# A change to a kernel

A Trainium2 kernel in raw Bass. Each change is traced through the code before it is run; then its result is given, and at the end why.

## The inputs

From the reference program:

~~~python
D_MODEL = 2048
BATCH = 1
SEQ = 256
DEPTH = 1
DEC_BATCH = 1
DEC_SEQ = 256
PAST_LEN = 128
HEAD_DIM = 128
NA_HEADS = 8
GQA_Q_HEADS = 8
GQA_KV_HEADS = 2
GRID_W = 64
NA_ROWS_MAX = 8
NA_COLS = 16
NA_QCOL_BLOCK = 16
NA_KCOL_BLOCK = NA_QCOL_BLOCK + NA_COLS
Q_BLOCK = 128
ROPE_THETA = 10000.0
PLE_DIM = 256
D_FF = -(-8 * D_MODEL // (3 * 256)) * 256
RMS_EPS = 1e-6
NEG_INF = -1e30
NA_WIDTH = NA_HEADS * HEAD_DIM
GQA_Q_WIDTH = GQA_Q_HEADS * HEAD_DIM
GQA_KV_WIDTH = GQA_KV_HEADS * HEAD_DIM
IN_COLS = 3 * NA_WIDTH + GQA_Q_WIDTH + 2 * GQA_KV_WIDTH + 2 * D_MODEL
kernel_name = "hybrid_natten_gqa_sandwich_encoder"
_drawn_inputs = setup_inputs
def setup_inputs(seed: int = 0) -> dict:
    key = jax.random.key(seed)
    ks = jax.random.split(key, 24)
    f32 = jnp.float32
    def w(k, shape, fan_in):
        return jax.random.normal(k, shape, f32) * fan_in ** -0.5
    def gain(k, shape):
        return 1.0 + 0.1 * jax.random.normal(k, shape, f32)
    return {
        "x_prompt": jax.random.normal(ks[0], (BATCH, SEQ, D_MODEL), f32),
        "x_sample": jax.random.normal(ks[1], (DEC_BATCH, DEC_SEQ, D_MODEL), f32),
        "p_prompt": jax.random.normal(ks[2], (DEPTH, BATCH, SEQ, PLE_DIM), f32),
        "p_sample": jax.random.normal(ks[3], (DEPTH, DEC_BATCH, DEC_SEQ, PLE_DIM), f32),
        "g_pre_mix": gain(ks[4], (DEPTH, D_MODEL)),
        "w_in": w(ks[5], (DEPTH, D_MODEL, IN_COLS), D_MODEL),
        "rpb": 0.1 * jax.random.normal(ks[6], (DEPTH, NA_HEADS, 2 * NA_ROWS_MAX - 1, 2 * NA_COLS - 1), f32),
        "g_q": gain(ks[7], (DEPTH, HEAD_DIM)),
        "g_k": gain(ks[8], (DEPTH, HEAD_DIM)),
        "w_branch_a": w(ks[9], (DEPTH, NA_WIDTH, D_MODEL), NA_WIDTH),
        "w_branch_b": w(ks[10], (DEPTH, GQA_Q_WIDTH, D_MODEL), GQA_Q_WIDTH),
        "w_out": w(ks[11], (DEPTH, D_MODEL, D_MODEL), D_MODEL),
        "g_post_mix": gain(ks[12], (DEPTH, D_MODEL)),
        "g_pre_ffn": gain(ks[13], (DEPTH, D_MODEL)),
        "w_ffn_in": w(ks[14], (DEPTH, D_MODEL, 2 * D_FF), D_MODEL),
        "w_ffn_out": w(ks[15], (DEPTH, D_FF, D_MODEL), D_FF),
        "g_post_ffn": gain(ks[16], (DEPTH, D_MODEL)),
        "w_ple": w(ks[17], (DEPTH, PLE_DIM, D_MODEL), PLE_DIM),
        "w_ple_gate": w(ks[18], (DEPTH, D_MODEL, D_MODEL), D_MODEL),
        "g_ple": gain(ks[19], (DEPTH, D_MODEL)),
    }
def setup_inputs(seed=0):
    import zlib
    import numpy as np
    out = dict(_drawn_inputs(seed))
    spreads = {}
    factors = {}
    for name, (base, spread) in spreads.items():
        noise = np.random.default_rng([zlib.crc32(name.encode()), seed]).standard_normal(out[name].shape)
        drawn = base * np.exp(spread * noise) if base else spread * noise
        out[name] = __import__('jax').numpy.asarray(drawn.astype(out[name].dtype))
    for name, factor in factors.items():
        out[name] = (out[name] * factor).astype(out[name].dtype)
    return out
~~~

## The kernel

This version passes the check below. Parts that the changes do not touch are left out, as marked.

~~~python
from contextlib import ExitStack
import numpy as np
import concourse.bass as bass
from concourse import mybir
F32 = mybir.dt.float32
F32R = mybir.dt.float32r
ALU = mybir.AluOpType
ACT = mybir.ActivationFunctionType
AX_X = mybir.AxisListType.X
P = 128
T = 512
GROUPS = 2
S = T // GROUPS
TT = T // P
D = 2048
KT = D // P
DH = 128
HEADS = 8
KV = 2
PER_KV = HEADS // KV
GRID = 64
NA_COLS = 16
NA_ROWS_MAX = 8
# ... lines 24 to 28 left out
EPS = 1e-6
SCALE = DH ** -0.5
NEG = -1e30
HALF = 8
PADC = 128
# ... lines 34 to 40 left out
GATE_UNITS = 4
# ... lines 42 to 58 left out
NORM_FFN_IN = 1 + KV * (1 + PER_KV)
MIX, FFN, PLE_N = range(3)
G_PRE, G_POST, G_FFN, G_PFFN, G_PLE = range(5)
B_SCORE, B_PT, B_NORM, B_MISC = 2, 4, 6, 7
GATE_BANKS = (6, 5, 4, 3)
B_X_NORM = 7
FB = D // T
# ... lines 66 to 71 left out
B_H_NORM = 5
D_BANKS = (6, 7) * 8
def plain(n):
    if not isinstance(n, int):
        return n - SKIP_GATES
    return n - SKIP if n >= N_FO else n - SKIP_GATES if n >= N_ATT else n
def w_in_order():
    order = [first + m for m in (0, 1) for first in (T_GA, T_GB)]
    order += [first + m for m in range(GATE_UNITS, KT) for first in (T_GA, T_GB)]
# ... lines 81 to 85 left out
ATT_TILES = 2 * (GATE_UNITS // 2 + GATE_PAIRS)
END_TILES = ATT_TILES + KV * GROUP_UNITS
BLOCK_ENDS = tuple(plain(n) for n in (*(N_OUT + 4 * f + 3 for f in range(FB)), N_EMBED_B - 1,
                                      *(N_PLE + 4 * f + 3 for f in range(FB))))
def out_unit_list():
    return [(c, k0, kn, fb, kq) for c, (k0, kn) in enumerate(FO_CHUNKS) for fb in range(FB) for kq in range(kn // 4)]
OUT_LIST = out_unit_list()
# ... lines 93 to 99 stand in the diff
SUM_AT = {1: 1, 3: 2, 4: 3, 6: 4}
LAST_READ = (1, 5, 1, 3, 4, 6, 7)
def shape_constants():
    half = DH // 2
# ... lines 104 to 121 left out
    first = np.clip(qc - NA_COLS // 2, 0, GRID - NA_COLS)
# ... lines 123 to 125 left out
def build(nc, xT, x_tok, pT, gains, gain_rows, gains_qk, w_in, rpb, w_branch_a, w_branch_b, w_out, w_ffn_in, w_ffn_out,
          w_ple, w_ple_gate, rope_cos, rope_sin, rope_rot, flip, col_mask, ident, y):
    ctx = ExitStack()
    with ctx:
        KB = 1024
        R_X = 16512
        R_Q = R_X + 64 * KB
        R_O = R_Q + 64 * KB
        R_W = R_O + 32 * KB
        R_S = R_W + 40 * KB
        def at(name, off, shape, dt=F32):
            return nc.alloc_sbuf_tensor_at(name, shape, dt, offset=off)
        act_hi = at("act_hi", R_X, [P, KT, T], F32R)
        act_lo = at("act_lo", R_X + 32 * KB, [P, KT, T], F32R)
# ... lines 140 to 155 left out
        vb_tok_lo = at("vb_tok_lo", R_Q + 56 * KB, [P, TT, DH], F32R)
        va_tok_lo = at("va_tok_lo", R_Q + 58 * KB, [P, TT, DH], F32R)
        rope_c = at("rope_c", R_Q + 60 * KB, [P, T])
# ... lines 159 to 166 stand in the diff
        probs_T_lo = at("probs_T_lo", R_Q + 48 * KB, [P, GROUPS, 2, S], F32R)
        rot_f = at("rot_f", R_Q + 54 * KB, [P, P])
        rot_t = at("rot_t", R_Q + 54 * KB + 512, [P, P], F32R)
        gate_out = at("gate_out", R_Q + 60 * KB, [P, 2, T])
# ... lines 171 to 177 stand in the diff
        head_f = at("head_f", R_O, [P, KT, T])
        gate_in = at("gate_in", R_O, [P, 2, 2, T])
        mix_a = at("mix_a", R_O + 8 * KB, [P, T])
# ... lines 181 to 187 left out
        d1 = at("d1", R_Q, [P, HALF, 2, S], F32R)
        t2 = at("t2", R_Q + 16 * KB, [P, HALF, 2, S], F32R)
        d2 = at("d2", R_Q + 32 * KB, [P, HALF, 2, S], F32R)
# ... lines 191 to 213 left out
        w_raw = at("w_raw", R_W, [P, 2, HALF, P])
        w_hi = at("w_hi", R_W + 8 * KB, [P, 4, HALF, P], F32R)
        w_lo = at("w_lo", R_W + 24 * KB, [P, 4, HALF, P], F32R)
# ... lines 217 to 224 left out
        sq_sum = at("sq_sum", R_S + 3 * KB, [P, T])
        junk = at("junk", R_S + 3 * KB, [P, T])
        diag = at("diag", R_S + 5 * KB, [P, TT, P])
        g_t = at("g_t", R_S + 7 * KB, [P, 5, KT])
# ... lines 229 to 231 left out
        var = at("var", tiny + 64, [P, TT])
# ... lines 233 to 241 left out
        ssq_h = at("ssq_h", tiny + 512, [P, TT])
        eps_h = at("eps_h", tiny + 544, [P, TT])
        bank = ctx.enter_context(nc.psum_tensor("bank", [P, 8, T], F32))
# ... lines 245 to 249 left out
        def sem(name):
            return ctx.enter_context(nc.semaphore(name))
        def wait_block(engine, i, t):
            if t < TT - 1:
                engine.wait_ge(block_done, (TT - 1) * i + t + 1)
            else:
                engine.wait_ge(unit_done, BLOCK_ENDS[i] + 1)
        raw_landed = [sem("raw_landed0"), sem("raw_landed1")]
        hi_ready = sem("hi_ready")
        lo_ready = sem("lo_ready")
        unit_done = sem("unit_done")
        unit_read = sem("unit_read")
        x_landed = [sem(f"x_landed{i}") for i in range(5)]
# ... lines 263 to 266 left out
        ones_set = sem("ones_set")
# ... lines 268 to 270 left out
        pad_stored = sem("pad_stored")
        table_landed = sem("table_landed")
        flipped = sem("flipped")
# ... lines 274 to 282 stand in the diff
        norm_var = sem("norm_var")
        norm_root = sem("norm_root")
        norm_diag = sem("norm_diag")
# ... lines 286 to 390 left out
        x_tok_v = x_tok.rearrange("(t p) (f c) -> p t f c", p=P, c=T)
# ... lines 392 to 394 left out
        def _(sp):
            def fetch(n, half, src, shape=None):
                sp.wait_ge(lo_ready, 2 * n + half + 1)
                dst = w_raw[:, half] if shape is None else w_raw[:, half].rearrange("p s c -> p (s c)").rearrange(
                    "p (k c) -> p k c", k=shape)
                sp.dma_start(dst, src).then_inc(raw_landed[half], 16)
            def fetch_tile(n, w, tile):
                for half in range(2):
                    sp.wait_ge(lo_ready, 2 * n + half + 1)
                    sp.dma_start(w_raw[:, half].rearrange("p k c -> p (k c)"),
                                 w[bass.ds(tile, 1), half].rearrange("a p c -> p (a c)")).then_inc(raw_landed[half], 16)
            def fetch_pair(w, g, u, p, q, h, free):
                order = (0, 2, 3, 1) if q == 1 and free else (0, 2, 1, 3)
                for kind in order:
                    half, tile, last_op = kind % 2, (g, g, u, u)[kind], (5, 5, 4, 6)[kind]
                    if free is None:
                        sp.wait_ge(lo_ready, p * PRODUCTS + (h + 3 + last_op - 2 * PRODUCTS))
                    else:
                        free(kind)
# ... lines 414 to 426 stand in the diff
                if kind == 3:
                    sp.wait_ge(lo_ready, H_GATES + 2)
                if kind == 1:
                    sp.wait_ge(d_lo_ready, 16)
            for p in range(GATE_PAIRS):
                fetch_pair(w_in, GATE_UNITS + 2 * p, GATE_UNITS + 2 * p + 1, p, p % 4, H_GATES,
                           (free_of_x, free_of_x_odd)[p] if p < 2 else None)
            last_gate_ops = (GATE_PAIRS - 1) * PRODUCTS
            sp.wait_ge(lo_ready, last_gate_ops + (H_GATES + 2))
            for i in range(2):
                sp.dma_start(x_back[i][:], x_v[:, 4 * i:4 * i + 4, S:]).then_inc(x_landed[0], 16)
            fetch_tile(N_ATT, w_in, ATT_TILES)
# ... lines 439 to 447 left out
            sp.wait_ge(pad_stored, 16)
            rows = 2 * NA_ROWS_MAX - 1
            for h in range(HEADS):
                for rl in range(2):
                    first = (h * rows + NA_ROWS_MAX - 1 - 2 - rl) * PADC
                    sp.dma_start(bias_flipped[rl * GRID:(rl + 1) * GRID, h],
                                 bass.AP(pad_dram, first, [[1, GRID], [PADC, E_ROWS], [1, GRID]])).then_inc(
# ... lines 455 to 469 left out
            for slot in range(2):
                sp.wait_ge(gate_stored[slot], 8 * (2 * GATE_UNITS + GATE_PAIRS))
# ... lines 472 to 475 left out
            with sp.Fori(1, KT // 2) as i:
                for slot in range(2):
# ... lines 478 to 480 left out
                    sp.wait_ge(unit_read, plain(n))
# ... lines 482 to 503 left out
            def fetch_out(j):
                _, k0, _, fb, kq = OUT_LIST[j]
# ... lines 506 to 546 left out
            for j in range(FT):
                c, _, _, fb, kq = OUT_LIST[j]
# ... lines 549 to 556 left out
                if j == 14:
                    sp.wait_ge(unit_done, plain(N_FO + 12))
                if 14 <= j < 17:
                    fetch_hidden(2, j - 14, j - 13)
                if j == 26:
                    sp.wait_ge(unit_done, plain(N_FO + 24))
                if 26 <= j < 28:
                    fetch_hidden(3, j - 26, j - 25)
                if j == 38:
                    sp.wait_ge(unit_done, plain(N_FO + 36))
# ... lines 567 to 576 left out
            sp.wait_ge(unit_done, plain(N_EMBED_B) + 1)
# ... lines 578 to 590 left out
        def _(pool):
            def root(q):
                pool.wait_ge(norm_var, q + 1)
                nc.gpsimd.tensor_tensor(rs[:], var[:], minus_half[:], ALU.pow).then_inc(norm_root, 1)
# ... lines 595 to 605 stand in the diff
                root(q)
            def root_t(which, t0, t1, count):
                pool.wait_ge(nat_var, count)
# ... lines 609 to 612 left out
            root_t(FFN, 0, TT, 2)
            for t in range(TT):
                root_t(PLE_N, t, t + 1, 3 + t)
        @block.scalar
        def _(act):
            def split_hi(n, par, half, free=True):
                act.wait_ge(raw_landed[half], 16 * plain(n) + 16)
                nc.scalar.copy(w_hi[:, 2 * par + half], w_raw[:, half]).then_inc(hi_ready, 1)
            def next_hi(n, par):
                act.wait_ge(unit_done, plain(n) + 1)
                for half in range(2):
                    split_hi(n + 2, par, half)
            act.dma_start(g_t[:], gains).then_inc(gains_landed, 16)
            act.dma_start(gqk_t[:], gains_qk).then_inc(gains_landed, 16)
            act.wait_ge(pad_set, 1)
            act.dma_start(rpb_pad[:, 48:48 + 2 * NA_COLS - 1], rpb).then_inc(rpb_landed, 16)
            act.wait_ge(ones_set, 2)
            nc.scalar.copy(psum_p[:, 0], minus_half[:]).then_inc(warmed, 1)
            act.wait_ge(warmed, 1)
            act.wait_ge(gains_landed, 32)
            def x_hi(k):
                for i, (first, _) in enumerate(X_PARTS):
                    if k == first:
# ... lines 636 to 659 stand in the diff
                if w == 12:
                    act.wait_ge(unit_done, GATE_UNITS)
                ks = slice(2 * g, 2 * g + 2)
                src = d3_f[g // 2][:, 2 * (g % 2):2 * (g % 2) + 2] if o == 3 else d_f[o][:, ks]
                dst = act_hi[:, ks, S:] if o == 3 else (d1, t2, d2)[o][:, ks, 0]
                nc.scalar.copy(dst, src).then_inc(d_hi_ready, 1)
# ... lines 666 to 668 left out
            def product_high(p, q, j, h):
# ... lines 670 to 674 left out
                src = w_sum if kind is None else w_four[par][kind]
                nc.scalar.copy(w_hi[:, (h + PRODUCTS * q + j) % 4], src).then_inc(hi_ready, 1)
            def store_pair(p, slot):
                act.wait_ge(pair_out, p + 1)
# ... lines 679 to 689 stand in the diff
            product_high(0, 0, 0, H_GATES)
            product_high(0, 0, 1, H_GATES)
            for w in range(8, 12):
                diff_high(w)
            act.wait_ge(unit_done, 4)
# ... lines 695 to 698 left out
            for p in range(GATE_PAIRS):
                for j in range(PRODUCTS):
                    act.wait_ge(op_done, p * PRODUCTS + j + 1)
                    if j == 0:
                        nc.scalar.copy(first_product[:], bank[:, 0, 0:S]).then_inc(first_kept, 1)
# ... lines 704 to 712 left out
            act.wait_ge(x_landed[0], 48)
            for k in range(HALF):
                nc.scalar.activation(act_hi[:, k, S:], x_back[k // 4][:, k % 4], ACT.Identity,
                                     scale=g_t[:, G_PRE, k:k + 1]).then_inc(x_hi_ready, 1)
            store_pair(GATE_PAIRS - 1, (GATE_PAIRS - 1) % 2)
            act.wait_ge(const_landed, 48)
            nc.scalar.copy(rot_t[:], rot_f[:]).then_inc(rot_ready, 1)
            def head_norm_inputs(n, g):
                act.wait_ge(unit_read, plain(n) + 2)
                nc.scalar.activation(qk_sq[:], qk_raw[:], ACT.Square).then_inc(qk_sq_ready, 1)
                nc.scalar.activation(qk_hi[:], qk_raw[:], ACT.Identity,
                                     scale=gqk_t[:, g:g + 1]).then_inc(qk_hi_ready, 1)
            def rope_high(e, dst):
                act.wait_ge(rope_done, e + 1)
                nc.scalar.copy(dst[:], rope_c[:]).then_inc(rope_hi_ready, 1)
            def na_high(n, dst):
                act.wait_ge(unit_read, plain(n) + 2)
                nc.scalar.copy(dst[:], qkv_f[:]).then_inc(na_hi_ready, 1)
            def exps(ready, value, src, which, scale, done):
                act.wait_ge(ready, value)
                for t in range(TT):
                    ins = nc.scalar.activation(probs[:, t], src[:, t], ACT.Exp, bias=neg_top[:, which, t:t + 1],
                                               scale=scale, accum_out=psum_p[:, which, t:t + 1])
                    ins.then_inc(done, 1)
            def evacuate_pT(ready, value, done):
                act.wait_ge(ready, value)
                for g in range(GROUPS):
                    nc.scalar.copy(probs_T_hi[:, g].rearrange("p a b -> p (a b)"), bank[:, B_PT + g]).then_inc(done, 1)
            def store_gate(n, slot, m, which):
                act.wait_ge(unit_read, plain(n) + 2)
                act.dma_start(gate_dram.ap()[m, which], gate_out[:, slot]).then_inc(gate_stored[slot], 16)
            scores = bank[:, B_SCORE:B_SCORE + 2].rearrange("p g (q s) -> p (g q) s", q=2)
            def turned_values(hd):
                act.wait_ge(va_turned, hd + 1)
                nc.scalar.copy(va_tok_hi[:].rearrange("p a b -> p (a b)"), bank[:, B_NORM]).then_inc(va_hi_ready, 1)
# ... lines 748 to 806 left out
            def square_sum(src, which, t, fb):
                if which or fb or t:
                    act.wait_ge(squared, (which * FB + fb) * TT + t)
                nc.scalar.activation(junk[:], src, ACT.Square,
                                     accum_out=ssq[:, which, t, fb:fb + 1]).then_inc(squared, 1)
# ... lines 812 to 833 left out
            def high(which, k, banks):
                act.wait_ge(turned_h, which * KT + k + 1)
                src = bank[:, banks[k % len(banks)]]
                if which == 0:
                    nc.scalar.activation(act_hi[:, k], src, ACT.Identity,
                                         scale=g_t[:, G_FFN, k:k + 1]).then_inc(resid_hi_ready, 1)
                else:
                    nc.scalar.copy(act_hi[:, k], src).then_inc(resid_hi_ready, 1)
            def square_h(t):
# ... lines 843 to 845 left out
                nc.scalar.activation(sums[:, 0].rearrange("p f c -> p (f c)"),
                                     resid[:, t].rearrange("p f c -> p (f c)"), ACT.Square,
                                     accum_out=ssq_h[:, t:t + 1]).then_inc(h_squared, 1)
# ... lines 849 to 920 left out
            def seven(p0, first=False, last=False):
                for q in range(4):
# ... lines 923 to 942 left out
                    nc.scalar.copy(hid_st[:, q % 2, 0], gu[:].rearrange("p a t -> p (a t)")).then_inc(hid_hi_ready, 1)
# ... lines 944 to 948 left out
            for j, (c, _, _, fb, kq) in enumerate(OUT_LIST):
# ... lines 950 to 956 left out
                if j == 38:
                    act.wait_ge(p_landed, 32)
                    nc.scalar.copy(p_hi[:], p_f[:]).then_inc(p_hi_ready, 1)
# ... lines 960 to 964 left out
            for k in range(KT):
                high(1, k, TURN_B_BANKS)
                if k == 2:
                    act.wait_ge(unit_done, plain(N_EMBED_B) + 1)
# ... lines 969 to 995 left out
        def _(dve):
            def split_lo(n, par, half):
                dve.wait_ge(hi_ready, 2 * n + half + 1)
                nc.vector.tensor_tensor(w_lo[:, 2 * par + half], w_raw[:, half],
                                        w_hi[:, 2 * par + half].bitcast(F32), ALU.subtract).then_inc(lo_ready, 1)
            def next_lo(n, par):
# ... lines 1002 to 1008 stand in the diff
                dve.wait_ge(norm_root, q + 1)
                if not first:
                    dve.wait_ge(norm_spread, q)
                nc.vector.tensor_tensor(diag[:], ident_t[:].unsqueeze(1).to_broadcast([P, TT, P]),
                                        rs[:].unsqueeze(2).to_broadcast([P, TT, P]), ALU.mult).then_inc(norm_diag, 1)
            def evacuate(n, par, dst):
                dve.wait_ge(unit_done, plain(n) + 1)
                nc.vector.tensor_tensor(dst, bank[:, par], rstd[:], ALU.mult).then_inc(unit_read, 1)
            nc.vector.memset(top[:], 0.0).then_inc(lo_ready, 1)
            nc.vector.memset(neg_top[:], 0.0).then_inc(lo_ready, 1)
            nc.vector.memset(inv_p[:], 0.0).then_inc(unit_read, 1)
            dve.wait_ge(gains_landed, 32)
            def x_lo(k):
# ... lines 1022 to 1046 stand in the diff
                    dve.wait_ge(flipped, i + 1)
                    nc.vector.tensor_tensor(
                        bias[:].rearrange("p h e c -> p (h e) c")[:, 8 * i:8 * i + 8],
                        bank[:, B_SCORE + i % 4].rearrange("p (a c) -> p a c", c=GRID),
                        mask_t[:].unsqueeze(1).to_broadcast([P, 8, GRID]), ALU.add).then_inc(bias_read, 1)
            x00, x01, x10, x11 = x_f[:, :HALF, :S], x_f[:, :HALF, S:], x_f[:, HALF:, :S], x_f[:, HALF:, S:]
            def difference(o):
                first, second, third = d_f
                dve.wait_ge(x_hi_ready, KT + (KT if o else HALF))
                if o == 0:
                    ins = nc.vector.tensor_tensor(first, x00, x01, ALU.subtract)
                elif o == 1:
                    dve.wait_ge(nat_d, 1)
                    ins = nc.vector.scalar_tensor_tensor(second, x11, -1.0, first, ALU.mult, ALU.subtract)
                elif o == 2:
                    ins = nc.vector.tensor_tensor(third, x11, x01, ALU.subtract)
                else:
                    dve.wait_ge(nat_d, 3)
                    for half in range(2):
                        ins = nc.vector.scalar_tensor_tensor(d3_f[half][:], second[:, 4 * half:4 * half + 4], -1.0,
                                                             x10[:, 4 * half:4 * half + 4], ALU.mult, ALU.subtract)
                ins.then_inc(nat_d, 1)
            def diff_low(w):
                o, g = divmod(w, 4)
                dve.wait_ge(d_hi_ready, w + 1)
                if w == 0:
                    dve.wait_ge(nat_d, 4)
                ks = slice(2 * g, 2 * g + 2)
                src = d3_f[g // 2][:, 2 * (g % 2):2 * (g % 2) + 2] if o == 3 else d_f[o][:, ks]
                hi = act_hi[:, ks, S:] if o == 3 else (d1, t2, d2)[o][:, ks, 0]
                lo = act_lo[:, ks, S:] if o == 3 else (d1, t2, d2)[o][:, ks, 1]
                nc.vector.tensor_tensor(lo, src, hi.bitcast(F32), ALU.subtract).then_inc(d_lo_ready, 1)
            def first_gate(u):
                dve.wait_ge(unit_done, u + 1)
                nc.vector.tensor_tensor(gate_st[:, u // 2, u % 2], bank[:, GATE_BANKS[u]], rstd[:],
                                        ALU.mult).then_inc(unit_read, 1)
            def product_low(p, q, j, h):
                par, (_, kind) = q % 2, PRODUCT_FROM[j]
                src = w_sum if kind is None else w_four[par][kind]
                slot = (h + PRODUCTS * q + j) % 4
                dve.wait_ge(hi_ready, p * PRODUCTS + (h + j + 1))
                nc.vector.tensor_tensor(w_lo[:, slot], src, w_hi[:, slot].bitcast(F32), ALU.subtract).then_inc(lo_ready, 1)
            def weight_sum(p, q, i, h):
# ... lines 1090 to 1093 left out
                if i == 1:
                    dve.wait_ge(lo_ready, low_before - 2)
# ... lines 1096 to 1101 left out
                elif i == 3:
                    dve.wait_ge(lo_ready, low_before)
                    dve.wait_ge(w_summed, p * 4 + 2)
                    dst, x, y = a11, w_sum, a11
                else:
                    dve.wait_ge(lo_ready, low_before + 1)
# ... lines 1108 to 1110 left out
                nc.vector.tensor_tensor(dst, x, y, ALU.add).then_inc(w_summed, 1)
            def product(j):
                return bank[:, j, 0:S]
            def combine(dst, x, y):
                return nc.vector.tensor_tensor(dst, x, y, ALU.add).then_inc(combined, 1)
            difference(0)
# ... lines 1117 to 1137 stand in the diff
            weight_sum(0, 0, 2, H_GATES)
            weight_sum(0, 0, 3, H_GATES)
            product_low(0, 0, 1, H_GATES)
            for w in range(8, 12):
                diff_low(w)
            first_gate(3)
# ... lines 1144 to 1150 stand in the diff
                if sign is None:
                    return nc.vector.tensor_tensor(dst, flat, rstd[:], ALU.mult)
                return nc.vector.scalar_tensor_tensor(dst, flat, sign, rstd[:], ALU.mult, ALU.mult)
# ... lines 1154 to 1193 left out
            for k in range(HALF):
                dve.wait_ge(x_hi_ready, 2 * KT + k + 1)
                nc.vector.scalar_tensor_tensor(act_lo[:, k, S:], x_back[k // 4][:, k % 4], g_t[:, G_PRE, k:k + 1],
                                               act_hi[:, k, S:].bitcast(F32), ALU.mult,
                                               ALU.subtract).then_inc(x_lo_ready, 1)
            def low_part(e, g):
                dve.wait_ge(qk_hi_ready, e + 1)
                nc.vector.scalar_tensor_tensor(qk_lo[:], qk_raw[:], gqk_t[:, g:g + 1], qk_hi[:].bitcast(F32),
                                               ALU.mult, ALU.subtract).then_inc(qk_lo_ready, 1)
            def na_low(value, hi, lo):
                dve.wait_ge(na_hi_ready, value)
                nc.vector.tensor_tensor(lo[:], qkv_f[:], hi[:].bitcast(F32), ALU.subtract).then_inc(na_lo_ready, 1)
            def rope(e, q, g, hi, lo):
                dve.wait_ge(qk_rotated, e + 1)
                nc.vector.tensor_tensor(rope_s[:], bank[:, B_MISC], sin_t[:], ALU.mult).then_inc(rope_s_ready, 1)
# ... lines 1209 to 1247 left out
            def head(j, r, first=False):
                e0 = j * (PER_KV + 1)
# ... lines 1250 to 1301 left out
            for j in range(KV):
                n0 = N_ATT + j * GROUP_UNITS
                e0 = j * (PER_KV + 1)
# ... lines 1305 to 1396 left out
            def low(which, k, banks):
                dve.wait_ge(resid_hi_ready, which * KT + k + 1)
                src = bank[:, banks[k % len(banks)]]
# ... lines 1400 to 1580 left out
            def add_block(c, fb, t):
                src = bank[:, 4 * (fb % 2) + t]
# ... lines 1583 to 1658 left out
        def _(pe):
            def unit(n, par, terms, fillers=0, gate=None, hooks=None, free=True,
                     half_sem=None):
                if free:
                    pe.wait_ge(unit_read, plain(n) - fillers)
                for idx, (b, hi, lo, start, stop) in enumerate(terms):
                    half, sub = divmod(idx, HALF)
                    slot = 2 * par + half
                    if hooks and idx in hooks:
                        hooks[idx]()
                    if sub == 0:
                        pe.wait_ge(lo_ready, 2 * n + (half + 3))
                    if gate:
                        gate(idx)
                    nc.tensor.matmul(bank[:, b], w_hi[:, slot, sub], hi, start=start, stop=False)
                    nc.tensor.matmul(bank[:, b], w_hi[:, slot, sub], lo, start=False, stop=False)
                    last = nc.tensor.matmul(bank[:, b], w_lo[:, slot, sub], hi, start=False, stop=stop)
                    if half_sem is not None and idx == HALF - 1:
                        last.then_inc(half_sem, 1)
                last.then_inc(unit_done, 1)
            def tall(b):
                return [(b, act_hi[:, k], act_lo[:, k], k == 0, k == KT - 1) for k in range(KT)]
            def sum_tokens(src, b):
                for t in range(TT):
                    last = nc.tensor.matmul(bank[:, b, t:t + 1], src[:, t * P:(t + 1) * P], ones[:, 0:1],
                                            start=True, stop=True)
                last.then_inc(norm_summed, 1)
            def spread(q, b):
                pe.wait_ge(norm_diag, q + 1)
                nc.tensor.matmul(bank[:, b], ones[:], diag[:].rearrange("p a b -> p (a b)"), start=True,
                                 stop=True).then_inc(norm_spread, 1)
# ... lines 1690 to 1720 left out
            def sum_and_rotate(e):
                pe.wait_ge(qk_sq_ready, e + 1)
                sum_tokens(qk_sq, B_NORM)
                pe.wait_ge(qk_lo_ready, e + 1)
                nc.tensor.matmul(bank[:, B_MISC], rot_t[:], qk_hi[:], start=True, stop=False)
                nc.tensor.matmul(bank[:, B_MISC], rot_t[:], qk_lo[:], start=False, stop=True).then_inc(qk_rotated, 1)
            def flip_bias(first, end):
                flat = bias_flipped[:].rearrange("p h e c -> p (h e c)")
# ... lines 1729 to 1738 stand in the diff
            def own_values(n, hd):
                pe.wait_ge(unit_read, plain(n) + 2)
                turn_values(qkv_f, B_NORM, va_turned)
# ... lines 1742 to 1754 left out
            def head(j, r, first=False):
                e0 = j * (PER_KV + 1)
                n = r * HEAD_UNITS + (N_ATT + j * GROUP_UNITS + 2)
# ... lines 1758 to 1764 stand in the diff
                    else:
                        pe.wait_ge(table_landed, 16 * 2 * HEADS)
                        pe.wait_ge(mask_landed, 32)
# ... lines 1768 to 1770 left out
                else:
                    unit(n, 0, tall(0))
                    own_values(n + (-1), last_hd)
                    values_b(j, last_hd)
                unit(n + 1, 1, tall(1))
# ... lines 1776 to 1781 left out
                sum_and_rotate(r + (e0 + 1))
                unit(n + 2, 0, tall(0), hooks={HALF: lambda: spread(r + (e0 + 2), B_NORM)})
                pe.wait_ge(rope_lo_ready, r + (e0 + 2))
# ... lines 1785 to 1788 left out
                    values_a(last_hd)
                unit(n + 3, 1, tall(1))
                pe.wait_ge(probs_b, hd * TT + TT)
# ... lines 1792 to 1802 stand in the diff
                    return tile[:, k, 0], tile[:, k, 1]
                kk, ts = {0: (k, slice(0, S)), 3: (HALF + k, slice(0, S)), 5: (HALF + k, slice(S, T)),
                          6: (k, slice(S, T))}[j]
                return act_hi[:, kk, ts], act_lo[:, kk, ts]
            def half_product(p, q, j, h):
                pe.wait_ge(lo_ready, p * PRODUCTS + (h + j + 3))
                slot = (h + PRODUCTS * q + j) % 4
                out = bank[:, j, 0:S]
                for k in range(HALF):
                    hi, lo = moving(j, k)
                    nc.tensor.matmul(out, w_hi[:, slot, k], hi, start=k == 0, stop=False)
                    nc.tensor.matmul(out, w_hi[:, slot, k], lo, start=False, stop=False)
                    last = nc.tensor.matmul(out, w_lo[:, slot, k], hi, start=False, stop=k == HALF - 1)
                last.then_inc(op_done, 1)
            for p in range(GATE_PAIRS):
                for j in range(PRODUCTS):
                    if p == 0:
                        if j == 3:
                            pe.wait_ge(unit_read, GATE_UNITS + 1)
# ... lines 1822 to 1826 left out
            def second_half_first(n, b):
                pe.wait_ge(lo_ready, 2 * n + 4)
                for idx, k in enumerate((*range(HALF, KT), *range(HALF))):
                    half, sub = divmod(k, HALF)
                    if k < HALF:
                        pe.wait_ge(x_lo_ready, KT + k + 1)
                    nc.tensor.matmul(bank[:, b], w_hi[:, half, sub], act_hi[:, k], start=idx == 0, stop=False)
                    nc.tensor.matmul(bank[:, b], w_hi[:, half, sub], act_lo[:, k], start=False, stop=False)
                    last = nc.tensor.matmul(bank[:, b], w_lo[:, half, sub], act_hi[:, k], start=False,
                                            stop=idx == KT - 1)
                last.then_inc(unit_done, 1)
            for j in range(KV):
                n0 = N_ATT + j * GROUP_UNITS
                e0 = j * (PER_KV + 1)
                if j:
                    unit(n0, 0, tall(0))
                    own_values(n0 - 1, j * PER_KV - 1)
                    values_b(j - 1, j * PER_KV - 1)
# ... lines 1845 to 1857 stand in the diff
            unit(N_GATES, 0, tall(0))
            own_values(N_GATES - 1, HEADS - 1)
            values_b(KV - 1, HEADS - 1)
            unit(N_GATES + 1, 1, tall(1))
            probs_of_a(HEADS - 1)
            unit(N_GATES + 2, 0, tall(0))
            values_a(HEADS - 1)
            unit(N_GATES + 3, 1, tall(1))
            def branch(slot):
                return [(2 * slot + k // HEADS, head_hi[:, k], head_lo[:, k], k % HEADS == 0,
                         k % HEADS == HEADS - 1) for k in range(KT)]
            def first_branch(k):
                pe.wait_ge(head_lo_ready, k + 1)
                if k == HEADS:
                    pe.wait_ge(unit_read, plain(N_BRANCH) + 1)
# ... lines 1873 to 1885 left out
            def end_block(last, t):
                last.then_inc(block_done if t < TT - 1 else unit_done, 1)
            def wide_unit(n, base, kq, gate=None, before=None, free=None):
                par = n % 2
                if kq < 3 or gate:
                    for i in range(4):
# ... lines 1892 to 1894 left out
                        if i % 2 == 0:
                            pe.wait_ge(lo_ready, 2 * n + i // 2 + 3)
# ... lines 1897 to 1905 left out
                    if kq < 3:
                        last.then_inc(unit_done, 1)
                else:
                    pe.wait_ge(lo_ready, 2 * n + 4)
# ... lines 1910 to 1915 left out
            for fb in range(FB):
# ... lines 1917 to 1920 left out
                for kq in range(4):
                    wide_unit(N_OUT + 4 * fb + kq, WIDE_BANKS[fb], kq,
                              gate=(lambda k: pe.wait_ge(mix_lo_ready, k + 1)) if fb == 0 else None)
# ... lines 1924 to 1949 left out
            def pair(n, banks):
                turned = 2
                for k in range(KT + LAG):
# ... lines 1953 to 1955 left out
                    for u, idx in ((0, k), (1, k - LAG)):
                        if not 0 <= idx < KT:
                            continue
                        half, sub = divmod(idx, HALF)
# ... lines 1960 to 1990 left out
            unit(N_FFN + 2, (N_FFN + 2) % 2, tall(IN_BANKS[2]), free=False,
                 hooks={HALF: lambda: spread(NORM_FFN_IN, B_H_NORM)})
# ... lines 1993 to 2018 left out
            for j, (c, k0, kn, fb, kq) in enumerate(OUT_LIST):
                n = N_FO + j
                par = n % 2
                src = (hid_c, hid_d)[c % 2]
# ... lines 2023 to 2057 left out
            for fb in range(FB):
                if fb > 1:
                    pe.wait_ge(sig_ready, TT * (fb - 1))
                for kq in range(4):
                    if fb:
                        wide_unit(N_PLE + 4 * fb + kq, WIDE_BANKS[fb], kq)
                    else:
                        wide_unit(N_PLE + kq, WIDE_BANKS[0], kq, before=turn_ahead,
                                  gate=lambda k: pe.wait_ge(resid_lo_ready, KT + k + 1),
                                  free=lambda t: pe.wait_ge(embed_read, 3 * TT + t + 1))
# ... lines 2068 to 2084 left out
        "w_in": lay(tall_tiles(np.asarray(w_in)[0])[w_in_order()]),
# ... lines 2086 to 2102 left out
~~~

## The check

Each version is built for the chip and then run in the instruction-level simulator with its race detector on. The run must end, and the outputs must be finite and agree with the reference within bounds. A version can fail by a data race, a semaphore race, a deadlock, NaN or inf, wrong values, a read of memory that it has not written, or a refusal by the build. The simulator fills memory that was never written with NaN and refuses most reads of bytes that still belong to an earlier tile. The race detector takes semaphore waits and drains, with what follows from them, as order. Queue order serves between TensorE's matmuls and transposes, except in the row-tile case below; on another engine it does not order a compute instruction's write after an earlier compute instruction's read, whatever the distance. It also counts as data races, when nothing orders them, two engines on one PSUM bank and 32-partition quadrant, reads included; two matmuls from different row tiles of one tiling mode into one bank and quadrant; and two Pool instructions in which different Q7 cores both read or both write the same 16 partitions, the cores being counted from each operand's start partition. A wait on an engine's compute instruction covers its earlier compute instructions. Most reads of SBUF or PSUM bytes last written under another tensor's name are refused, padding included.

## Change 1, to the kernel above

~~~diff
--- before.py
+++ after.py
@@ -93,7 +93,7 @@
 LAG = 5
 TURNS_AHEAD = 3
 EMBED_BANKS = ((4, 0), (0, 4))
-X_SQ_BY_ACT = 12
+FIRST_LAG = 4
 X_PARTS = ((0, 1), (1, 4), (4, 8), (8, 12), (12, 16))
 BIAS_PARTS = HEADS * E_ROWS * GRID // T
 PRODUCT_FROM = ((0, 0), (1, None), (3, 0), (0, 1), (2, 2), (4, None), (0, 3))
@@ -159,8 +159,8 @@
         qkv_f = at("qkv_f", R_Q + 52 * KB, [P, T])
         qk_sq = at("qk_sq", R_Q + 60 * KB, [P, T])
         qk_raw = at("qk_raw", R_Q + 62 * KB, [P, T])
-        x_sq = at("x_sq", R_Q + 16 * KB, [P, X_SQ_BY_ACT, T])
-        x_sq_last = at("x_sq_last", R_Q, [P, KT - X_SQ_BY_ACT, T])
+        x_rows = tuple(at(f"x_rows{i}", R_Q + (48 + 8 * i) * KB, [P, FB, T]) for i in range(2))
+        w_first = at("w_first", R_Q + 32 * KB, [P, 2, HALF, P])
         na_scores = at("na_scores", R_Q + 40 * KB, [P, TT, S])
         probs = at("probs", R_Q + 40 * KB, [P, TT, S])
         probs_T_hi = at("probs_T_hi", R_Q + 44 * KB, [P, GROUPS, 2, S], F32R)
@@ -171,7 +171,7 @@
         bias_flipped = at("bias_flipped", R_Q + 40 * KB, [P, HEADS, E_ROWS, GRID])
         flip_t = at("flip_t", R_Q + 55 * KB, [P, P])
         mask_t = at("mask_t", R_Q + 55 * KB + 512, [P, GRID])
-        rpb_pad = at("rpb_pad", R_Q + 53 * KB, [HEADS * (2 * NA_ROWS_MAX - 1), PADC])
+        rpb_pad = at("rpb_pad", R_Q + 44 * KB, [HEADS * (2 * NA_ROWS_MAX - 1), PADC])
         head_hi = at("head_hi", R_Q, [P, KT, T], F32R)
         head_lo = at("head_lo", R_Q + 32 * KB, [P, KT, T], F32R)
         x_f = at("x_f", R_O, [P, KT, T])
@@ -274,9 +274,9 @@
         bias_read = sem("bias_read")
         x_hi_ready = sem("x_hi_ready")
         x_lo_ready = sem("x_lo_ready")
-        x_sq_p = sem("x_sq_p")
-        x_sq_s = sem("x_sq_s")
-        x_sq_added = sem("x_sq_added")
+        first_landed = [sem("first_landed0"), sem("first_landed1")]
+        rows_landed = sem("rows_landed")
+        rows_squared = sem("rows_squared")
         pair_out = sem("pair_out")
         rstd_ready = sem("rstd_ready")
         norm_summed = sem("norm_summed")
@@ -414,13 +414,30 @@
                     sp.dma_start(w_four[q % 2][kind].rearrange("p k c -> p (k c)"),
                                  w[bass.ds(tile, 1), half].rearrange("a p c -> p (a c)")).then_inc(
                                      four_landed[q % 2][kind], 16)
-            for i, (first, end) in enumerate(X_PARTS):
+            def fetch_x(i):
+                first, end = X_PARTS[i]
                 sp.dma_start(x_f[:, first:end], x_v[:, first:end]).then_inc(x_landed[i], 16)
-                if i == 0:
-                    fetch_tile(0, w_in, 0)
+            def fetch_rows(t):
+                if t >= 2:
+                    sp.wait_ge(rows_squared, t - 1)
+                sp.dma_start(x_rows[t % 2][:], x_tok_v[:, t]).then_inc(rows_landed, 16)
+            for half in range(2):
+                fetch_x(2 * half)
+                sp.dma_start(w_raw[:, half].rearrange("p k c -> p (k c)"), w_in[0, half]).then_inc(raw_landed[half], 16)
+                fetch_x(2 * half + 1)
+                sp.dma_start(w_first[:, half].rearrange("p k c -> p (k c)"), w_in[1, half]).then_inc(
+                    first_landed[half], 16)
+            fetch_x(4)
+            fetch_tile(2, w_in, 2)
+            fetch_rows(0)
             sp.dma_start(ident_t[:], ident).then_inc(ident_landed, 16)
-            for n in range(1, GATE_UNITS):
-                fetch_tile(n, w_in, n)
+            sp.wait_ge(rows_landed, 16)
+            fetch_rows(1)
+            sp.wait_ge(rows_landed, 32)
+            fetch_rows(2)
+            fetch_tile(3, w_in, 3)
+            sp.wait_ge(rows_landed, 48)
+            fetch_rows(3)
             def free_of_x(kind):
                 sp.wait_ge(nat_d, 4)
             def free_of_x_odd(kind):
@@ -595,11 +612,6 @@
             nc.gpsimd.memset(rpb_pad[:], 0.0).then_inc(pad_set, 1)
             nc.gpsimd.memset(ones[:], 1.0).then_inc(ones_set, 1)
             nc.gpsimd.memset(minus_half[:], -0.5).then_inc(ones_set, 1)
-            for k in range(X_SQ_BY_ACT):
-                for i, (first, _) in enumerate(X_PARTS):
-                    if k == first:
-                        pool.wait_ge(x_landed[i], 16)
-                nc.gpsimd.tensor_tensor(x_sq[:, k], x_f[:, k], x_f[:, k], ALU.mult).then_inc(x_sq_p, 1)
             pool.wait_ge(ones_set, 2)
             root(0)
             with pool.Fori(1, NORM_FFN_IN) as q:
@@ -636,24 +648,31 @@
                         act.wait_ge(x_landed[i], 16)
                 nc.scalar.activation(act_hi[:, k], x_f[:, k], ACT.Identity,
                                      scale=g_t[:, G_PRE, k:k + 1]).then_inc(x_hi_ready, 1)
-            split_hi(0, 0, 0)
-            for k in range(KT):
-                x_hi(k)
-                if k == HALF - 3:
-                    split_hi(0, 0, 1)
+            def first_hi(half):
+                act.wait_ge(first_landed[half], 16)
+                nc.scalar.copy(w_hi[:, 2 + half], w_first[:, half]).then_inc(hi_ready, 1)
+            def scale_x(first, end):
+                for k in range(first, end):
+                    act.wait_ge(x_lo_ready, k + 1)
+                    nc.scalar.activation(x_f[:, k], x_f[:, k], ACT.Identity,
+                                         scale=g_t[:, G_PRE, k:k + 1]).then_inc(x_hi_ready, 1)
+            def square_rows(t):
+                act.wait_ge(rows_landed, 16 * t + 16)
+                if t:
+                    act.wait_ge(rows_squared, t)
+                rows = x_rows[t % 2][:].rearrange("p f c -> p (f c)")
+                nc.scalar.activation(rows, rows, ACT.Square, accum_out=ssq_h[:, t:t + 1]).then_inc(rows_squared, 1)
+            for half in range(2):
+                split_hi(0, 0, half)
+                for k in range(HALF * half, HALF * half + FIRST_LAG):
+                    x_hi(k)
+                first_hi(half)
+                for k in range(HALF * half + FIRST_LAG, HALF * half + HALF):
+                    x_hi(k)
+                if half == 0:
                     act.wait_ge(rpb_landed, 16)
                     act.dma_start(pad_dram.ap(), rpb_pad[:]).then_inc(pad_stored, 16)
-            split_hi(1, 1, 0)
-            for k in range(X_SQ_BY_ACT, KT):
-                nc.scalar.activation(x_sq_last[:, k - X_SQ_BY_ACT], x_f[:, k], ACT.Square).then_inc(x_sq_s, 1)
-            split_hi(1, 1, 1)
-            act.wait_ge(x_sq_p, X_SQ_BY_ACT)
-            for k in range(KT):
-                act.wait_ge(x_lo_ready, k + 1)
-                if k == X_SQ_BY_ACT:
-                    act.wait_ge(x_sq_s, KT - X_SQ_BY_ACT)
-                nc.scalar.activation(x_f[:, k], x_f[:, k], ACT.Identity,
-                                     scale=g_t[:, G_PRE, k:k + 1]).then_inc(x_hi_ready, 1)
+            scale_x(0, KT)
             def diff_high(w):
                 o, g = divmod(w, 4)
                 act.wait_ge(nat_d, o + 1)
@@ -679,11 +698,15 @@
                 act.dma_start(gate_dram.ap()[p + GATE_UNITS].rearrange("g p t -> p g t"), gate_st[:, slot]).then_inc(
                     gate_stored[slot], 16)
             next_hi(0, 0)
+            square_rows(0)
+            square_rows(1)
             for w in range(4):
                 diff_high(w)
             next_hi(1, 1)
+            square_rows(2)
             for w in range(4, 8):
                 diff_high(w)
+            square_rows(3)
             store_first_gate(0)
             store_first_gate(1)
             act.wait_ge(unit_done, 3)
@@ -1002,7 +1025,7 @@
                 for half in range(2):
                     split_lo(n + 2, par, half)
             def mean_square(q, width, src_bank):
-                dve.wait_ge(norm_summed, q + 1)
+                dve.wait_ge(norm_summed, q)
                 nc.vector.tensor_scalar(var[:], bank[:, src_bank, 0:TT], 1.0 / width, EPS, ALU.mult,
                                         ALU.add).then_inc(norm_var, 1)
             def diagonal(q, first=False):
@@ -1022,25 +1045,18 @@
                 dve.wait_ge(x_hi_ready, k + 1)
                 nc.vector.scalar_tensor_tensor(act_lo[:, k], x_f[:, k], g_t[:, G_PRE, k:k + 1],
                                                act_hi[:, k].bitcast(F32), ALU.mult, ALU.subtract).then_inc(x_lo_ready, 1)
-            split_lo(0, 0, 0)
-            for k in range(KT):
-                x_lo(k)
-                if k == HALF - 2:
-                    split_lo(0, 0, 1)
-            split_lo(1, 1, 0)
-            split_lo(1, 1, 1)
-            dve.wait_ge(x_sq_p, 8)
-            nc.vector.tensor_tensor(x_sq[:, 0:4], x_sq[:, 0:4], x_sq[:, 4:8], ALU.add).then_inc(x_sq_added, 1)
-            dve.wait_ge(x_sq_p, 12)
-            dve.wait_ge(x_sq_added, 1)
-            nc.vector.tensor_tensor(x_sq[:, 0:4], x_sq[:, 0:4], x_sq[:, 8:12], ALU.add).then_inc(x_sq_added, 1)
-            dve.wait_ge(x_sq_s, 4)
-            dve.wait_ge(x_sq_added, 2)
-            nc.vector.tensor_tensor(x_sq[:, 0:4], x_sq[:, 0:4], x_sq_last[:], ALU.add).then_inc(x_sq_added, 1)
-            dve.wait_ge(x_sq_added, 3)
-            nc.vector.tensor_tensor(x_sq[:, 0:2], x_sq[:, 0:2], x_sq[:, 2:4], ALU.add).then_inc(x_sq_added, 1)
-            dve.wait_ge(x_sq_added, 4)
-            nc.vector.tensor_tensor(sq_sum[:], x_sq[:, 0], x_sq[:, 1], ALU.add).then_inc(x_sq_added, 1)
+            def first_lo(n, half):
+                dve.wait_ge(hi_ready, 2 * half + n + 1)
+                src = (w_raw, w_first)[n][:, half]
+                nc.vector.tensor_tensor(w_lo[:, 2 * n + half], src, w_hi[:, 2 * n + half].bitcast(F32),
+                                        ALU.subtract).then_inc(lo_ready, 1)
+            for half in range(2):
+                first_lo(0, half)
+                for k in range(HALF * half, HALF * half + FIRST_LAG):
+                    x_lo(k)
+                first_lo(1, half)
+                for k in range(HALF * half + FIRST_LAG, HALF * half + HALF):
+                    x_lo(k)
             def bias_parts(first, end):
                 dve.wait_ge(mask_landed, 32)
                 for i in range(first, end):
@@ -1117,21 +1133,26 @@
             split_lo(2, 0, 0)
             difference(1)
             split_lo(2, 0, 1)
-            mean_square(0, D, B_X_NORM)
+            dve.wait_ge(pad_stored, 16)
             difference(2)
+            difference(3)
+            split_lo(3, 1, 0)
+            for w in range(4):
+                diff_low(w)
+            split_lo(3, 1, 1)
+            dve.wait_ge(rows_squared, TT)
+            nc.vector.tensor_scalar(var[:], ssq_h[:], 1.0 / D, EPS, ALU.mult, ALU.add).then_inc(norm_var, 1)
+            for w in range(4, 6):
+                diff_low(w)
             dve.wait_ge(ident_landed, 16)
             diagonal(0, True)
-            difference(3)
-            for w in range(4):
+            for w in range(6, 8):
                 diff_low(w)
             dve.wait_ge(norm_spread, 1)
             nc.vector.tensor_copy(rstd[:], bank[:, B_X_NORM]).then_inc(rstd_ready, 1)
             dve.wait_ge(rstd_ready, 1)
             first_gate(0)
             first_gate(1)
-            next_lo(1, 1)
-            for w in range(4, 8):
-                diff_low(w)
             first_gate(2)
             weight_sum(0, 0, 1, H_GATES)
             product_low(0, 0, 0, H_GATES)
@@ -1144,7 +1165,6 @@
             product_low(0, 0, 2, H_GATES)
             product_low(0, 0, 3, H_GATES)
             weight_sum(0, 0, 4, H_GATES)
-            dve.wait_ge(pad_stored, 16)
             def rows_out(src, p, which, sign=None):
                 dst = gate_st[:, p % 2, which]
                 flat = src[:].rearrange("p a t -> p (a t)")
@@ -1729,10 +1749,6 @@
                 for i in range(first, end):
                     nc.tensor.matmul(bank[:, B_SCORE + i % 4], flip_t[:], flat[:, i * T:(i + 1) * T], start=True,
                                      stop=True).then_inc(flipped, 1)
-            def sum_x():
-                pe.wait_ge(ones_set, 2)
-                pe.wait_ge(x_sq_added, 5)
-                sum_tokens(sq_sum, B_X_NORM)
             def turn_group_values(j):
                 pe.wait_ge(unit_read, GATE_UNITS + j * GROUP_UNITS + 3)
                 turn_values(qkv_f, B_PT, vb_turned)
@@ -1758,7 +1774,8 @@
                 hd = r + j * PER_KV
                 last_hd = hd + (-1)
                 if first:
-                    unit(n, 0, tall(0), hooks={HALF: lambda: spread(e0 + 1, B_NORM)})
+                    unit(n, 0, tall(0), hooks={HALF: lambda: spread(e0 + 1, B_NORM)} if j else
+                         {3: lambda: sum_and_rotate(e0), HALF + 4: lambda: spread(e0 + 1, B_NORM)})
                     if j:
                         pe.wait_ge(rope_s_ready, e0 + 1)
                         values_a(last_hd)
@@ -1792,11 +1809,24 @@
                 turn_probs(turned_b)
                 pe.wait_ge(na_lo_ready, hd * 2 + 2)
                 score((qa_hi, qa_lo), (ka_hi, ka_lo), score_a)
-            unit(0, 0, tall(GATE_BANKS[0]), gate=lambda k: pe.wait_ge(x_lo_ready, k + 1), free=False)
-            unit(1, 1, tall(GATE_BANKS[1]), free=False)
-            sum_x()
-            unit(2, 0, tall(GATE_BANKS[2]), free=False, hooks={HALF - 2: lambda: spread(0, B_X_NORM)})
-            unit(3, 1, tall(GATE_BANKS[3]), free=False)
+            for k in range(KT + FIRST_LAG):
+                for u, idx in ((0, k), (1, k - FIRST_LAG)):
+                    if not 0 <= idx < KT:
+                        continue
+                    half, sub = divmod(idx, HALF)
+                    slot, b = 2 * u + half, GATE_BANKS[u]
+                    if sub == 0:
+                        pe.wait_ge(lo_ready, 2 * half + u + 3)
+                    if u == 0:
+                        pe.wait_ge(x_lo_ready, k + 1)
+                    nc.tensor.matmul(bank[:, b], w_hi[:, slot, sub], act_hi[:, idx], start=idx == 0, stop=False)
+                    nc.tensor.matmul(bank[:, b], w_hi[:, slot, sub], act_lo[:, idx], start=False, stop=False)
+                    last = nc.tensor.matmul(bank[:, b], w_lo[:, slot, sub], act_hi[:, idx], start=False,
+                                            stop=idx == KT - 1)
+                    if idx == KT - 1:
+                        last.then_inc(unit_done, 1)
+            unit(2, 0, tall(GATE_BANKS[2]), free=False)
+            unit(3, 1, tall(GATE_BANKS[3]), free=False, hooks={6: lambda: spread(0, B_X_NORM)})
             def moving(j, k):
                 if j in (1, 2, 4):
                     tile = {1: d1, 2: t2, 4: d2}[j]
@@ -1845,13 +1875,13 @@
                     unit(n0 + 1, 1, tall(1))
                     probs_of_a(j * PER_KV - 1)
                     pe.wait_ge(head_b_read, j * PER_KV)
+                    sum_and_rotate(e0)
                 else:
                     pe.wait_ge(first_kept, GATE_PAIRS)
                     second_half_first(n0, 0)
                     pe.wait_ge(combined, GATE_PAIRS * PRODUCTS)
                     unit(n0 + 1, 1, tall(1))
                     pe.wait_ge(rot_ready, 1)
-                sum_and_rotate(e0)
                 head(j, 0, True)
                 with pe.Fori(1, PER_KV) as r:
                     head(j, r)
~~~

### Trace

1. Hunks in order.
- `X_SQ_BY_ACT` gives way to `FIRST_LAG = 4`.
- `x_sq`, `x_sq_last` go; new `x_rows0/1` at R_Q+48 and +56 KiB (8 KiB each), `w_first` at R_Q+32 KiB (8 KiB).
- `rpb_pad` moves from R_Q+53 to R_Q+44 KiB.
- Semaphores `x_sq_*` go; `first_landed[2]`, `rows_landed`, `rows_squared` come.
- SP: x parts, `w_raw`, `w_first` interleaved; four `fetch_rows`.
- Pool: the square loop goes.
- ACT: `first_hi`, `scale_x`, `square_rows`; new start order; four `square_rows` calls.
- DVE: `mean_square` waits `norm_summed >= q`; `first_lo`; first `var` from `ssq_h`; `pad_stored` wait moves up.
- PE: `sum_x` goes; units 0 and 1 interleave on banks 6, 5; `spread(0)` moves into unit 3; `sum_and_rotate(0)` becomes a hook.

2. `hi_ready` and `lo_ready` counts. ACT order: `split_hi(0,0,0)`=1, `first_hi(0)`=2, `split_hi(0,0,1)`=3, `first_hi(1)`=4. `first_lo` waits `2*half+n+1` = 1, 2, 3, 4, which matches. Two memsets give `lo_ready` 2, then 3 (n0,h0), 4 (n1,h0), 5 (n0,h1), 6 (n1,h1). PE waits `2*half+u+3` = 3, 4, 5, 6. `fetch_tile(2)` waits `lo_ready` 5 for half 0 (reader at 3) and 6 for half 1 (reader at 5). Both overwrites of `w_raw` are covered.

3. `raw_landed`. Before, `w_raw[:, half]` took tiles 0, 1, 2, 3, each `then_inc(raw_landed[half], 16)`: 16, 32, 48, 64. Now tile 1 goes to `first_landed`. So `raw_landed[half]` reads 16 after tile 0, 32 after `fetch_tile(2)`, 48 after `fetch_tile(3)`. `split_hi` is printed as unchanged: `act.wait_ge(raw_landed[half], 16 * plain(n) + 16)`. Does the wait still fit?

4. `next_hi(0, 0)` calls `split_hi(2, 0, 0)`. `plain(2)`: n is an int below `N_ATT`, so it returns 2; `N_ATT` lies above the gate units since `fetch_tile(N_ATT, ...)` follows the gate pairs. The wait is `raw_landed[0] >= 48`. After `fetch_tile(2)` the value is 32. The third increment comes from `fetch_tile(3, w_in, 3)`. No hunk alters `split_hi` (the hunks jump from line 605 to 636) or adds a compensating increment.

5. Can `fetch_tile(3)` be issued? Its half 0 waits `lo_ready >= 2*3+0+1 = 7`. The seventh increment is `split_lo(2, 0, 0)`, the next `lo_ready` increment after the four `first_lo` in the printed DVE stream (`difference(0)`, then `split_lo(2, 0, 0)`). That waits `hi_ready >= 2*2+0+1 = 5`. The fifth `hi_ready` is the copy in `split_hi(2, 0, 0)`, behind `raw_landed[0] >= 48`. The cycle: ACT waits on SP's DMA, SP waits on DVE, DVE waits on ACT.

6. SP stalls earlier still. Before `fetch_tile(3)` stands `fetch_rows(2)` with `sp.wait_ge(rows_squared, 1)`. `square_rows(0)` follows `next_hi(0, 0)` on ACT, which never returns. So SP stops at `rows_squared >= 1` while ACT stops at `raw_landed[0] >= 48`. Could another queue add 16? The printed increments of `raw_landed` are in `fetch`, `fetch_tile` and the new loop, all on SP, and SP's code up to `fetch_rows(2)` is printed in full. ACT's own DMAs increment `gains_landed`, `rpb_landed`, `pad_stored`. The value stays 32. The hang holds on every schedule.

7. What runs before the hang must be checked for an earlier fault. X waits: `x_hi(k)` waits `x_landed[i]` at k = 0, 1, 4, 8, 12; SP issues parts 0, 1, 2, 3, 4 with no wait. One DMA per semaphore at that time; `x_back` on `x_landed[0]` comes much later. No ambiguity.

8. First `w_raw` DMAs lost their `lo_ready` waits 1 and 2. Nothing touched `w_raw` earlier, so no order is needed. Shape: `w_in[0, half]` is [p, c], against a `p (k c)` destination of 1024 elements, the same data `fetch_tile` addresses. `fetch_tile(2)` increments `raw_landed[0]` after `lo_ready >= 5`, which follows ACT's wait at 16 through `hi_ready`; ordered.

9. `w_first` at R_Q+32..40 KiB aliases `d2`. DMA writes it, `first_hi` and `first_lo` read it under its own name after `first_landed` and `hi_ready`. `d2` is written by `diff_high(8..11)`, after the hang. The copy f32 to f32r on ScalarE has the same operand types as `split_hi`; SBUF on both sides is legal for ACT and DVE.

10. `rpb_pad` at R_Q+44 KiB, 512 bytes: Pool memset, then ACT's DMA behind `pad_set`, then the store behind `rpb_landed`. It clears `w_first` (ends at +40) and `x_rows0` (starts at +48). The placement of `d_f` is left out; the moved `dve.wait_ge(pad_stored, 16)` stands before `difference(2)`, which DVE does not reach. `difference(0)` runs once `x_hi_ready >= 24` and writes `d_f[0]`, whose address is not printed.

11. `scale_x` overwrites `x_f[:, k]` on ACT. It waits `x_lo_ready >= k+1`; `x_lo(k)` waited `x_hi_ready >= k+1`, so ACT's earlier read in `x_hi(k)` and DVE's read are both ordered. The removed `x_sq_p` and `x_sq_s` waits guarded readers that are gone.

12. `x_rows0` at +48..56 overlaps `rot_f`, `flip_t`, `mask_t`, `qkv_f`; `x_rows1` at +56..64 overlaps `rope_c`, `gate_out`. Their printed uses come after the gates; the loads of those constants are left out, and on SP they can only follow the stall. `fetch_rows(0)` and `(1)` are separated by `sp.wait_ge(rows_landed, 16)`, so one DMA is in flight on that semaphore.

13. PE loop: k=0 runs u=0 idx 0 on bank 6 with `start`; k=4 adds u=1 idx 0 on bank 5, `lo_ready >= 4`; k=8 slot 1, `lo_ready >= 5`; k=12 slot 3, `lo_ready >= 6`; k=15 gives `unit_done` 1; k=19 gives 2. Unit 1 reads `act_hi[:, idx]` behind the wait taken at k=idx. No cycle here: DVE's `first_lo(1,0)` comes after `x_lo(3)`, ACT's `first_hi(0)` after `x_hi(3)`. The groups use separate banks. `unit(2)` then waits `lo_ready >= 7` and stops. Pool stops in `root(0)` at `norm_var >= 1`.

14. Places past the hang, briefly. `norm_summed` loses one increment with `sum_x`, and `mean_square` waits `q`, consistent. `square_rows` counts 1..4 against `rows_squared >= TT`; `fetch_rows(2)` waits 1, `(3)` waits 2, each the reader of its slot. `split_hi(3)` would wait 64 against 48, the same shortfall. Apart from the wait of `fetch_rows(2)`, at which SP stops, none of this is reached.

15. Weighing. Raw Bass waits are plain instructions and no operand rule is broken, so the build should accept it. The accesses before the stall that the steps trace are ordered by the waits in steps 2 and 7 to 13; an alias of `d_f[0]` with a new tensor cannot be judged from the printed lines. The certain fault is the missing 16 on `raw_landed`: ACT at `>= 48`, SP at `rows_squared >= 1`, DVE at `hi_ready >= 5`, PE at `lo_ready >= 7`. The run is expected to deadlock at the start of unit 2.

Verdict before the run: it deadlocks (chance of passing: 2 in 100).

### Result

The version deadlocked.

~~~text
DeadlockException: Deadlock detected!
simulate(): machine quiescent with 46 timeline(s) still parked — deadlock:
  core 0 I-1269: parked on SemWait { wait: SyncWait { sync_type: semaphore, id: 132, ant_name: Some("norm_var"), wait_mode: sem_ge_imm, wait_value: Some(1), wait_reg: None }, receive_overhead_ns: 35 }
  core 0 I-1370: parked on SemWait { wait: SyncWait { sync_type: semaphore, id: 100, ant_name: Some("raw_landed0"), wait_mode: sem_ge_imm, wait_value: Some(48), wait_reg: None }, receive_overhead_ns: 8 }
  core 0 I-183: parked on SemWait { wait: SyncWait { sync_type: semaphore, id: 128, ant_name: Some("rows_squared"), wait_mode: sem_ge_imm, wait_value: Some(1), wait_reg: None }, receive_overhead_ns: 0 }
  core 0 I-3503: parked on SemWait { wait: SyncWait { sync_type: semaphore, id: 102, ant_name: Some("hi_ready"), wait_mode: sem_ge_imm, wait_value: Some(5), wait_reg: None }, receive_overhead_ns: 7 }
  core 0 I-6754: parked on SemWait { wait: SyncWait { sync_type: semaphore, id: 103, ant_name: Some("lo_ready"), wait_mode: sem_ge_imm, wait_value: Some(7), wait_reg: None }, receive_overhead_ns: 29 }
[cut]
~~~

## Trying a fix

Steps 4 to 6 explain raw_landed0 parked at 48, rows_squared at 1, hi_ready at 5, lo_ready at 7; norm_var follows. The message is cut there. Tile 1 must again count 16 on each raw_landed, which serves every later wait, left-out ones included, without two DMAs in flight.

~~~diff
--- before.py
+++ after.py
@@ -275,5 +275,4 @@
         x_hi_ready = sem("x_hi_ready")
         x_lo_ready = sem("x_lo_ready")
-        first_landed = [sem("first_landed0"), sem("first_landed1")]
         rows_landed = sem("rows_landed")
         rows_squared = sem("rows_squared")
@@ -426,6 +425,7 @@
                 sp.dma_start(w_raw[:, half].rearrange("p k c -> p (k c)"), w_in[0, half]).then_inc(raw_landed[half], 16)
                 fetch_x(2 * half + 1)
+                sp.wait_ge(raw_landed[half], 16)
                 sp.dma_start(w_first[:, half].rearrange("p k c -> p (k c)"), w_in[1, half]).then_inc(
-                    first_landed[half], 16)
+                    raw_landed[half], 16)
             fetch_x(4)
             fetch_tile(2, w_in, 2)
@@ -650,5 +650,5 @@
                                      scale=g_t[:, G_PRE, k:k + 1]).then_inc(x_hi_ready, 1)
             def first_hi(half):
-                act.wait_ge(first_landed[half], 16)
+                act.wait_ge(raw_landed[half], 32)
                 nc.scalar.copy(w_hi[:, 2 + half], w_first[:, half]).then_inc(hi_ready, 1)
             def scale_x(first, end):
~~~

Tiles 0, 1, 2 and 3 bring each `raw_landed` to 16, 32, 48 and 64, as `split_hi` expects. The new SP wait orders tile 1's increment after tile 0's, and `lo_ready` 5 and 6 order tile 2 after ACT's wait at 32. SP waits only for a DMA already issued. The likeliest hidden fault is an overlap of the new row tiles or `rpb_pad` with `d_f` or another tensor whose placement is left out. Chance of passing: 77 in 100.

The patched version passed the check.

The run confirms that the deadlock is gone and shows no second fault; the patched version was not run on a chip. The patch cures the fault but gives up `first_landed` and the overlap of the two tile loads: later x parts queue behind SP's new wait. PE's `lo_ready` 7 is in step 13, not 4 to 6. "Tile 1 must again count 16" is too strong: lower waits in `split_hi` would also fit the printed counts.

## Why change 1 failed

A wait whose missing increment stands behind its own successors is never met. This follows from the code: `raw_landed[half]` needs tile 3 for 48, and the fetch of tile 3 stands behind what ACT does after that wait. Before the change tiles 0, 1 and 2 all incremented `raw_landed`, so `16 * plain(n) + 16` was met at n = 2.

A chip would hang too (not run): the Trainium skill, in "Debugging Trainium Hangs", lists unsatisfiable semaphore waits as a cause of hangs.

The trace in hindsight. Steps 3 to 6 decided it, and the printed waits match steps 6, 13 and 15. Step 4 inferred `plain(2)` = 2 from an unprinted `N_ATT`; the printed wait value confirms it. Steps 10 and 12 rested on left-out lines (the address of `d_f`, the constant loads); the patched version, which leaves those placements alone, shows no race there in the simulator. The shortfall of step 14 (64 against 48) is the same fault, and the patched version removes it, since tile 1 counts on `raw_landed` again.

To carry over. When a change moves one DMA of a counted stream to another buffer and semaphore, recount every later wait on the old semaphore, including those in helpers the diff leaves untouched.
